# A change to a kernel

A Trainium2 kernel in Tile. Each change is traced through the code before it is run; then its result is given, and at the end why.

## The inputs

From the reference program:

~~~python
D_MODEL = 1024
BATCH = 1
SEQ = 512
DEPTH = 1
N_HEADS = 8
HEAD_DIM = 128
GDN_WIDTH = N_HEADS * HEAD_DIM
SC_WIDTH = D_MODEL
CONV_W = 3
CHUNK = 64
D_FF = 4 * D_MODEL
LN_EPS = 1e-5
RMS_EPS = 1e-6
L2_EPS = 1e-6
DEEPNORM_ALPHA = (2 * DEPTH) ** 0.25
DEEPNORM_BETA = (8 * DEPTH) ** -0.25
IN_SPLITS = (3 * GDN_WIDTH,
             GDN_WIDTH,
             2 * N_HEADS,
             2 * N_HEADS,
             SC_WIDTH,
             SC_WIDTH,
             SC_WIDTH,
             D_MODEL,
             D_MODEL)
IN_COLS = sum(IN_SPLITS)
kernel_name = 'hybrid_gdn_shortconv_deepnorm_encoder'
_drawn_inputs = setup_inputs
def setup_inputs(seed: int = 0) -> dict:
    key = jax.random.key(seed)
    ks = jax.random.split(key, 20)
    f32 = jnp.float32
    nrm = lambda k, shape, s: jax.random.normal(k, shape, f32) * s
    x = jax.random.normal(ks[0], (BATCH, SEQ, D_MODEL), f32)
    w_in = nrm(ks[1], (DEPTH, D_MODEL, IN_COLS), D_MODEL ** -0.5)
    conv_qkv = nrm(ks[2], (DEPTH, CONV_W, 3 * GDN_WIDTH), CONV_W ** -0.5)
    a_log = jnp.log(jax.random.uniform(ks[3], (DEPTH, 2, N_HEADS), f32, 1.0, 16.0))
    dt = jnp.exp(jax.random.uniform(ks[4], (DEPTH, 2, N_HEADS), f32,
                                    math_log(1e-3), math_log(1e-1)))
    dt_bias = dt + jnp.log(-jnp.expm1(-dt))
    gdn_norm_w = 1.0 + nrm(ks[5], (DEPTH, HEAD_DIM), 0.02)
    w_o_gdn = nrm(ks[6], (DEPTH, GDN_WIDTH, D_MODEL), GDN_WIDTH ** -0.5)
    conv_sc = nrm(ks[7], (DEPTH, CONV_W, SC_WIDTH), CONV_W ** -0.5)
    w_o_sc = nrm(ks[8], (DEPTH, SC_WIDTH, D_MODEL), SC_WIDTH ** -0.5)
    w_out = nrm(ks[9], (DEPTH, D_MODEL, D_MODEL), DEEPNORM_BETA * D_MODEL ** -0.5)
    ln1_g = 1.0 + nrm(ks[10], (DEPTH, D_MODEL), 0.02)
    ln1_b = nrm(ks[11], (DEPTH, D_MODEL), 0.02)
    w_up = nrm(ks[12], (DEPTH, D_MODEL, D_FF), D_MODEL ** -0.5)
    b_up = nrm(ks[13], (DEPTH, D_FF), 0.02)
    w_down = nrm(ks[14], (DEPTH, D_FF, D_MODEL), DEEPNORM_BETA * D_FF ** -0.5)
    b_down = nrm(ks[15], (DEPTH, D_MODEL), 0.02)
    ln2_g = 1.0 + nrm(ks[16], (DEPTH, D_MODEL), 0.02)
    ln2_b = nrm(ks[17], (DEPTH, D_MODEL), 0.02)
    return {'x': x, 'w_in': w_in, 'conv_qkv': conv_qkv, 'a_log': a_log, 'dt_bias': dt_bias,
            'gdn_norm_w': gdn_norm_w, 'w_o_gdn': w_o_gdn, 'conv_sc': conv_sc, 'w_o_sc': w_o_sc,
            'w_out': w_out, 'ln1_g': ln1_g, 'ln1_b': ln1_b, 'w_up': w_up, 'b_up': b_up,
            'w_down': w_down, 'b_down': b_down, 'ln2_g': ln2_g, 'ln2_b': ln2_b}
def setup_inputs(seed=0):
    import zlib
    import numpy as np
    out = dict(_drawn_inputs(seed))
    spreads = {}
    factors = {'gdn_norm_w': 22.599,
     'ln1_g': 2.792,
     'ln1_b': 2.751,
     'b_up': 4.773,
     'b_down': 18.726,
     'ln2_g': 8.122,
     'ln2_b': 8.191}
    for name, (base, spread) in spreads.items():
        noise = np.random.default_rng([zlib.crc32(name.encode()), seed]).standard_normal(out[name].shape)
        drawn = base * np.exp(spread * noise) if base else spread * noise
        out[name] = jnp.asarray(drawn.astype(out[name].dtype))
    for name, factor in factors.items():
        out[name] = (out[name] * factor).astype(out[name].dtype)
    return out
~~~

## The kernel

This version passes the check below. Parts that the changes do not touch are left out, as marked.

~~~python
# ... lines 1 to 4 stand in the diff
from concourse.masks import make_identity
from concourse._compat import with_exitstack
F32 = mybir.dt.float32
F32R = mybir.dt.float32r
I32 = mybir.dt.int32
AF = mybir.ActivationFunctionType
ALU = mybir.AluOpType
AX = mybir.AxisListType
P = 128
NT = 512
D = 1024
KT = D // P
NH = 8
NCH = 4
DFF = 4096
KF = DFF // P
TT = NT // P
ALPHA = 2.0 ** 0.25
# ... lines 23 to 28 stand in the diff
    ctx: ExitStack,
    tc: tile.TileContext,
    xT: bass.AP,
    x: bass.AP,
    w_in: bass.AP,
    w_ab: bass.AP,
    cw_qkv: bass.AP,
# ... lines 36 to 50 left out
    diag: bass.AP,
    out: bass.AP,
):
    nc = tc.nc
    act = nc.scalar.activation
    tt = nc.vector.tensor_tensor
    stt = nc.vector.scalar_tensor_tensor
    cons = ctx.enter_context(tc.tile_pool(name="cons", bufs=1))
    wpool = ctx.enter_context(tc.tile_pool(name="wpool", bufs=2))
    slab = ctx.enter_context(tc.tile_pool(name="slab", bufs=1))
    psum = ctx.enter_context(tc.tile_pool(name="psum", bufs=1, space=bass.MemoryType.PSUM))
    dram = ctx.enter_context(tc.tile_pool(name="dram", bufs=1, space=bass.MemoryType.DRAM))
    def ps(kind, name, shape=(P, NT)):
        return psum.tile(list(shape), F32, tag=kind, name=name, bufs={"m": 2, "g": 2, "l": 1, "s": 2, "o": 1}[kind])
# ... lines 65 to 87 stand in the diff
    wab = gnear.tile([P, KT, 32], F32, tag="lx", name="wab", bufs=2)
    wabs = gnear.tile([P, KT, 64], F32R, tag="dec", name="wabs", bufs=1)
    ones = cons.tile([P, P], F32, name="ones")
    nc.vector.memset(ones, 1.0)
    warm = ps("l", "warm")
    for i in range(10):
        nc.tensor.matmul(warm[:, :P], ones, ones, start=True, stop=True)
    first = {}
    def load_first(blk, half):
        if half == 0:
            first[blk] = (wpool.tile([P, KT * P], F32, tag="raw", name=f"raw_in{blk}", bufs=3),
                          *(wpool.tile([P, KT * P], F32R, tag=t, name=f"{t}_in{blk}") for t in ("wh", "wl")))
        c = slice(half * 4 * P, (half + 1) * 4 * P)
        raw, wh, wl = (t[:, c] for t in first[blk])
        nc.sync.dma_start(out=raw, in_=w_in[blk][:, c])
        split(wh, wl, raw)
    nc.sync.dma_start(out=wab, in_=w_ab)
    split(wabs[:, :, :32], wabs[:, :, 32:], wab)
    for k in range(KT):
        xr = slab.tile([P, NT], F32, tag="C", name=f"xr{k}", bufs=8)
        nc.sync.dma_start(out=xr, in_=xT[k])
        split(xh[k], xl[k], xr, nc.gpsimd if k == 3 else None)
        if k in FIRST:
            load_first(*FIRST[k])
    ident = cons.tile([P, P], F32, name="ident")
    make_identity(nc, ident)
    tri, madd = [], []
    for d in range(2):
        t = cons.tile([P, P], F32, name=f"tri{d}")
        m = cons.tile([P, P], F32, name=f"madd{d}")
        sg = 1 if d == 0 else -1
        nc.gpsimd.affine_select(out=t, in_=ones, pattern=[[sg, P]], compare_op=ALU.is_ge,
                                fill=0.0, base=0, channel_multiplier=-sg)
        nc.gpsimd.memset(m, 0.0)
        nc.gpsimd.affine_select(out=m, in_=m, pattern=[[sg, P]], compare_op=ALU.is_ge,
# ... lines 123 to 132 stand in the diff
    nc.sync.dma_start(out=cws, in_=cw_sc)
    alog = cons.tile([P, 16], F32, name="alog")
    nc.sync.dma_start(out=alog, in_=a_log.partition_broadcast(P))
    dtb = cons.tile([P, 16], F32, name="dtb")
    nc.sync.dma_start(out=dtb, in_=dt_bias.partition_broadcast(P))
    nw = cons.tile([P, 1], F32, name="nw")
    nc.sync.dma_start(out=nw, in_=norm_w)
    nwn = cons.tile([P, 1], F32, name="nwn")
    nc.vector.tensor_scalar(out=nwn, in0=nw, scalar1=-(128.0 ** 0.5), scalar2=None, op0=ALU.mult)
    bup = cons.tile([P, KF], F32, name="bup")
    nc.sync.dma_start(out=bup, in_=b_up)
    epsl = cons.tile([P, 1], F32, name="epsl")
    nc.vector.memset(epsl, LN_EPS)
# ... lines 146 to 151 stand in the diff
        for o, wk, xk in parts if k == 0 else parts[::-1]:
            nc.tensor.matmul(o, wk, xk, start=(k == 0 and xk is xh[0]), stop=(k == KT - 1 and xk is xh[k]))
    abT = gnear.tile([64, NT], F32, tag="lx", name="abT", bufs=2)
    nc.vector.tensor_copy(out=abT, in_=pab[:64])
    id2 = cons.tile([64, 32], F32, name="id2")
    for i in range(2):
        nc.vector.tensor_copy(out=id2[32 * i:32 * i + 32], in_=ident[32 * i:32 * i + 32, 32 * i:32 * i + 32])
    pabt = ps("g", "pabt")
    for c in range(NCH):
        nc.tensor.matmul(pabt[:, c * 32:(c + 1) * 32], abT[:, c * P:(c + 1) * P], id2, start=True, stop=True)
    ab = cons.tile([P, NCH, 32], F32, name="ab")
    nc.vector.tensor_copy(out=ab, in_=pabt[:, :NCH * 32].rearrange("p (c j) -> p c j", j=32))
    def sm(name, shape=(P, NCH, 16)):
        return cons.tile(list(shape), F32, name=name)
    scr = gnear.tile([P, 8, NCH, 16], F32, tag="dec", name="scr", bufs=1)
    av = scr[:, 0]
    tt(out=av, in0=ab[:, :, 0:16], in1=dtb.unsqueeze(1).broadcast_to([P, NCH, 16]), op=ALU.add)
    ea = sm("ea", (P, 16))
    act(out=ea, in_=alog, func=AF.Exp)
# ... lines 171 to 177 stand in the diff
    zz = scr[:, 4]
    tt(out=zz, in0=ex, in1=den, op=ALU.mult)
    z2 = scr[:, 5]
    tt(out=z2, in0=zz, in1=zz, op=ALU.mult)
    pl = scr[:, 6]
    nc.vector.tensor_scalar(out=pl, in0=z2, scalar1=2.0 / 17.0, scalar2=2.0 / 15.0, op0=ALU.mult, op1=ALU.add)
    tt(out=pl, in0=pl, in1=z2, op=ALU.mult)
    for j in (13, 11, 9, 7, 5, 3):
        stt(out=pl, in0=pl, scalar=2.0 / j, in1=z2, op0=ALU.add, op1=ALU.mult)
    stt(out=pl, in0=pl, scalar=2.0, in1=zz, op0=ALU.add, op1=ALU.mult)
    stt(out=pl, in0=av, scalar=0.0, in1=pl, op0=ALU.max, op1=ALU.add)
    gg = sm("gg", (P, 2, NCH, 8))
    for d in range(2):
        stt(out=gg[:, d], in0=pl[:, :, 8 * d:8 * d + 8], scalar=-1.0,
            in1=ea[:, 8 * d:8 * d + 8].unsqueeze(1).broadcast_to([P, NCH, 8]), op0=ALU.mult, op1=ALU.mult)
    be = sm("be", (P, 2, NCH, 8))
    for d in range(2):
        act(out=be[:, d], in_=ab[:, :, 16 + 8 * d:24 + 8 * d], func=AF.Exp, scale=-1.0)
    nc.vector.tensor_scalar(out=be, in0=be, scalar1=1.0, scalar2=None, op0=ALU.add)
    nc.vector.reciprocal(out=be, in_=be)
    nc.vector.tensor_scalar(out=be, in0=be, scalar1=-1.0, scalar2=None, op0=ALU.mult)
    pgc = ps("g", "pgc")
# ... lines 200 to 203 left out
    gc = sm("gc", (P, 2, NCH, 8))
    gcf = gc.rearrange("p d c h -> p (d c h)")
    nc.vector.tensor_copy(out=gcf, in_=pgc[:, 0:64])
    egc = sm("egc", (P, 2, NCH, 8))
    act(out=egc.rearrange("p d c h -> p (d c h)"), in_=gcf, func=AF.Exp)
    egl = sm("egl", (P, 2, NCH, 8))
    act(out=egl.rearrange("p d c h -> p (d c h)"), in_=pgc[:, 64:128], func=AF.Exp)
    ekd = sm("ekd", (P, 2, NCH, 8))
    ekdf = ekd.rearrange("p d c h -> p (d c h)")
    tt(out=ekdf, in0=pgc[:, 64:128], in1=gcf, op=ALU.subtract)
    act(out=ekdf, in_=ekdf, func=AF.Exp)
    pgt = ps("g", "pgt")
    nc.tensor.transpose(pgt[:64, :P], gcf, ident)
    gct = sm("gct", (64, P))
# ... lines 218 to 273 stand in the diff
        nc.vector.tensor_reduce(out=sq4, in_=q2t.rearrange("p (c b f) -> p b c f", b=4, f=32), axis=AX.X, op=ALU.add)
        sqd = dram.tile([4, 32, 4, NCH], F32, tag="sqd", name=f"sqd{h}", bufs=2)
        nc.sync.dma_start(out=sqd.rearrange("a t b c -> (a t) b c"), in_=sq4)
# ... lines 277 to 309 stand in the diff
                cs = slice(c * P, (c + 1) * P)
# ... lines 311 to 374 stand in the diff
            for c in range(NCH):
                for a in range(nq):
                    o = a ^ 1
# ... lines 378 to 383 stand in the diff
                for a in range(nq):
                    o = a ^ 1
                    nc.tensor.matmul(pyv[sl[a], c, :], x_[sl[o], c, :], N[sl[o], a % 2, c, sl[o]], start=True, stop=True)
            for a in range(nq):
                o = a ^ 1
                if a % 2 == 0:
                    nc.vector.tensor_copy(out=N[sl[a], 0, :, sl[o]], in_=pyv[sl[a]])
                else:
                    act(out=N[sl[a], 1, :, sl[o]], in_=pyv[sl[a]], func=AF.Copy)
        def inv32(a, c):
# ... lines 394 to 437 stand in the diff
    def gdn_end(h, ss, ot):
        so = gdn.tile([P, NCH], F32, tag="so", name=f"so{h}", bufs=2)
# ... lines 440 to 471 stand in the diff
        h = late.tile([P, KT, NT], F32R, tag="BH", name=f"{name}h", bufs=1)
        l = late.tile([P, KT, NT], F32R, tag="BL", name=f"{name}l", bufs=1)
        return h, l, [h[:, k, :] for k in range(KT)], [l[:, k, :] for k in range(KT)]
    _, _, sh, sl = pair16("s")
    for c in range(8):
        split(sh[c], sl[c], s32[c])
    yb = []
    for c in range(8):
        pyb = proj(w_o_sc[c], sh, sl, f"osc{c}")
        t = slab.tile([P, NT], F32, tag="C", name=f"yb{c}", bufs=8)
        act(out=t, in_=pyb, func=AF.Copy)
        yb.append(t)
    for c in range(8):
        pgb = proj(w_in[B_GB + c], xh, xl, f"in{B_GB + c}")
        t = slab.tile([P, NT], F32, tag="zt", name=f"sgb{c}", bufs=2)
# ... lines 487 to 493 stand in the diff
    sga = []
    for c in range(8):
        pga = proj(w_in[B_GA + c], xh, xl, f"in{B_GA + c}")
        t = slab.tile([P, NT], F32, tag="D", name=f"sga{c}", bufs=8)
        act(out=t, in_=pga, func=AF.Sigmoid)
        sga.append(t)
    ffn = ctx.enter_context(tc.tile_pool(name="ffn", bufs=1, side="right"))
    lnc = {}
    for nm, src in (("g", ln1_g), ("b", ln1_b), ("bd", b_down)):
        lnc[nm] = ffn.tile([P, D], F32, tag=nm, name=f"ln_{nm}")
        nc.sync.dma_start(out=lnc[nm], in_=src.partition_broadcast(P))
    xs = []
    for t in range(TT):
        xt_ = ffn.tile([P, D], F32, tag="xs", name=f"xs{t}", bufs=4)
        nc.sync.dma_start(out=xt_, in_=x[t])
        xs.append(xt_)
    mh = [slab.tile([P, NT], F32R, tag="A", name=f"mh{c}", bufs=16) for c in range(8)]
    ml = [slab.tile([P, NT], F32R, tag="A", name=f"ml{c}", bufs=16) for c in range(8)]
    for c in range(8):
        pya = proj(w_o_gdn[c], oh, ol, f"ogd{c}")
        tt(out=sga[c], in0=pya, in1=sga[c], op=ALU.mult)
        nc.gpsimd.tensor_tensor(out=sga[c], in0=sga[c], in1=yb[c], op=ALU.add)
        split(mh[c], ml[c], sga[c])
    def row_stats(y, n, name):
        w = D // n
        st6 = ffn.tile([P, n, 6], F32, tag=f"bn{n}", name=f"bn{name}", bufs=2)
        def part(j):
# ... lines 521 to 530 left out
    def load_w2(src, name):
        raw = wpool.tile([P, D], F32, tag="raw", name=f"raw_{name}", bufs=3)
        nc.sync.dma_start(out=raw, in_=src)
        wh = ffn.tile([P, D], F32R, tag="w2h", name=f"wh_{name}", bufs=4)
        wl = ffn.tile([P, D], F32R, tag="w2l", name=f"wl_{name}", bufs=4)
# ... lines 536 to 555 left out
    def finish1(t, accs):
        y = xs[t]
        part, end = row_stats(y, 2, f"1_{t}")
# ... lines 559 to 563 left out
        stt(out=y, in0=y, scalar=mv[:, 0:1], in1=lnc["g"], op0=ALU.subtract, op1=ALU.mult)
        stt(out=y, in0=y, scalar=rs, in1=lnc["b"], op0=ALU.mult, op1=ALU.add)
# ... lines 566 to 584 left out
        r = slab.tile([P, NT], F32, tag="zt", name=f"r{f}", bufs=2)
# ... lines 586 to 591 left out
    for f in range(HEAD):
        w = load_w(w_up[f], f"up{f}") if f < 2 else load_w2(w_up[f], f"up{f}")
        acc = ps("m" if f % 2 == 0 else "g", f"psup{f}")
# ... lines 595 to 599 left out
    for f in range(HEAD, KF):
        acc = proj(w_up[f], x1h, x1l, f"up{f}", kind="m" if f % 2 == 0 else "g")
# ... lines 602 to 609 left out
            hpair[k] = (wpool.tile([P, 2, NT], F32R, tag="wh", name=f"hh{k}"), wpool.tile([P, 2, NT], F32R, tag="wl", name=f"hl{k}"))
# ... lines 611 to 614 left out
    def finish2(t, accs):
# ... lines 616 to 618 left out
        part, end = row_stats(y, n, f"2_{t}")
# ... lines 620 to 641 left out
def _layout(x, w_in, conv_qkv, a_log, dt_bias, gdn_norm_w, w_o_gdn, conv_sc, w_o_sc, w_out,
# ... lines 643 to 645 left out
    def blocks(w):
        n = w.shape[1] // P
        return c(w.reshape(KT, P, n, P).transpose(2, 1, 0, 3)).reshape(n, P, KT * P)
    w = w_in[0]
    return {
        "xT": c(x[0].T).reshape(KT, P, NT),
        "x": c(x[0]).reshape(TT, P, D),
        "w_in": blocks(np.concatenate([w[:, :4096], w[:, 4128:]], axis=1)),
        "w_ab": c(w[:, 4096:4128].reshape(KT, P, 32).transpose(1, 0, 2)),
        "cw_qkv": c(conv_qkv[0].reshape(3, 24, P).transpose(2, 1, 0)),
        "a_log": c(a_log[0]).reshape(16),
        "dt_bias": c(dt_bias[0]).reshape(16),
        "norm_w": c(gdn_norm_w[0]).reshape(P, 1),
        "w_o_gdn": blocks(w_o_gdn[0]),
        "cw_sc": c(conv_sc[0].reshape(3, 8, P).transpose(2, 1, 0)),
        "w_o_sc": blocks(w_o_sc[0]),
        "w_out": c(w_out[0]).reshape(KT, P, D),
        "ln1_g": c(ln1_g[0]),
        "ln1_b": c(ln1_b[0]),
        "w_up": blocks(w_up[0]),
        "b_up": c(b_up[0].reshape(KF, P).T),
        "w_down": c(w_down[0]).reshape(KF, P, D),
# ... lines 668 to 674 stand in the diff
    import concourse.bacc as bacc
    from concourse.bass_utils import run_bass_kernel_spmd
    nc = bacc.Bacc("TRN2", target_bir_lowering=False, num_devices=1)
    arrays, args = {}, []
    for name, a in _layout(**{k: np.asarray(v) for k, v in inputs.items()}).items():
        arrays[f"in_{name}"] = a
        args.append(nc.dram_tensor(f"in_{name}", a.shape, mybir.dt.from_np(a.dtype), kind="ExternalInput").ap())
    args.append(nc.dram_tensor("out_y", (TT, P, D), F32, kind="ExternalOutput").ap())
# ... lines 683 to 685 left out
    return r.results[0]["out_y"].reshape(1, NT, D)
~~~

## The check

Each version is built for the chip and then run in the instruction-level simulator with its race detector on. The run must end, and the outputs must be finite and agree with the reference within bounds. A version can fail by a data race, a semaphore race, a deadlock, NaN or inf, wrong values, a read of memory that it has not written, or a refusal by the build. The simulator fills memory that was never written with NaN and refuses most reads of bytes that still belong to an earlier tile. Tile gives a tile its slot at its first write; tiles of one tag take their slots in the order in which the code first writes them, while other ready work may be reordered; a deadlock over slots is found when the kernel is built. The race detector takes semaphore waits and drains, with what follows from them, as order. Queue order serves between TensorE's matmuls and transposes, except in the row-tile case below; on another engine it does not order a compute instruction's write after an earlier compute instruction's read, whatever the distance. It also counts as data races, when nothing orders them, two engines on one PSUM bank and 32-partition quadrant, reads included; two matmuls from different row tiles of one tiling mode into one bank and quadrant; and two Pool instructions in which different Q7 cores both read or both write the same 16 partitions, the cores being counted from each operand's start partition. A wait on an engine's compute instruction covers its earlier compute instructions. Most reads of SBUF or PSUM bytes last written under another tensor's name are refused, padding included.

## Change 1, to the kernel above

~~~diff
--- before.py
+++ after.py
@@ -1,4 +1,4 @@
-from contextlib import ExitStack
+from contextlib import ExitStack, nullcontext
 import concourse.bass as bass
 import concourse.tile as tile
 from concourse import mybir
@@ -23,6 +23,27 @@
 LN_EPS = 1e-5
 NEG = -1e30
 FIRST = {0: (8, 0), 1: (8, 1), 3: (0, 0), 5: (0, 1)}
+REST = (7, 3, 2, 3, 2, 3, 2, 5, 4)
+BEGIN0 = (0, 6, 7, 8, 9, 11, 13, 14, 14, 14, 15, 17, 19, 21, 25, 25)
+KEYS0 = 4
+BEGIN = (0, 4, 5, 6, 7, 9, 16, 20, 21, 21, 22, -17, -15, -13, -9, -9)
+KEYS = 13
+MID = (2, 3, 4, 5, 6, 7, 8, 9, 10, 11, 12, 13, 14, 15, 16, 17, 18, 26, 32, 33, 34, 37, 39)
+MID0 = tuple(range(37, 53)) + (53, 62, 66, 67, 69, 73, 76)
+FAR = (0, 0, 2, 4, 4, 6, 9, 11, 11, 13, 16, 18, 20, 23, 24, 26, 34)
+SPLIT_AT = 1
+LOW_AFTER = 2
+CONV = ((1, 2, 2), (1, 2, 2), (1, 2, 2), (2, 2))
+SC = (1, 1, 1)
+Z = (0, 0)
+SUB_POOL = True
+QL_POOL = False
+RS_POOL = True
+KT_BUFS = 3
+WL_POOL = ()
+MANUAL = {mybir.EngineType.PE, mybir.EngineType.DVE, mybir.EngineType.Activation, mybir.EngineType.Pool}
+Y_BUFS = 3
+RG = 4
 B_Q, B_K, B_V, B_Z, B_SB, B_SC, B_SX, B_GA, B_GB = (8 * i for i in range(9))
 @with_exitstack
 def kernel_body(
@@ -65,23 +86,58 @@
     def split(hi, lo, src, lo_eng=None):
         act(out=hi, in_=src, func=AF.Copy)
         (lo_eng or nc.vector).tensor_tensor(out=lo, in0=src, in1=hi.bitcast(F32), op=ALU.subtract)
-    def load_w(src, name):
+    def load_raw(src, name):
         raw = wpool.tile([P, KT * P], F32, tag="raw", name=f"raw_{name}", bufs=3)
         nc.sync.dma_start(out=raw, in_=src)
+        return raw
+    def split_w(raw, name):
         wh = wpool.tile([P, KT * P], F32R, tag="wh", name=f"wh_{name}")
         wl = wpool.tile([P, KT * P], F32R, tag="wl", name=f"wl_{name}")
+        pool = name.startswith("in") and int(name[2:]) % 8 in WL_POOL
+        def low():
+            with tc.high_priority():
+                (nc.gpsimd if pool else nc.vector).tensor_tensor(out=wl, in0=raw, in1=wh.bitcast(F32), op=ALU.subtract)
         with tc.high_priority():
-            split(wh, wl, raw, nc.gpsimd if name.startswith("in") and int(name[2:]) % 2 else None)
+            act(out=wh, in_=raw, func=AF.Copy)
+        later(LOW_AFTER, low)
         return wh, wl
-    def proj(src, mh, ml, name, kind="m", w=None):
+    def load_w(src, name):
+        return split_w(load_raw(src, name), name)
+    loads, splits = [], []
+    clock, pending = [None], []
+    def later(steps, fn):
+        if clock[0] is None:
+            fn()
+        else:
+            pending.append((clock[0] + steps, fn))
+    def tick():
+        clock[0] += 1
+        for item in [p for p in pending if p[0] <= clock[0]]:
+            pending.remove(item)
+            item[1]()
+    def proj_steps(src, mh, ml, name, kind="m", w=None):
         wh, wl = w or load_w(src, name)
         acc = ps(kind, f"ps_{name}")
         for k in range(KT):
+            if k == 0 and loads:
+                loads.pop(0)()
+            if k == SPLIT_AT and splits:
+                splits.pop(0)()
             c = slice(k * P, (k + 1) * P)
             nc.tensor.matmul(acc, wh[:, c], mh[k], start=(k == 0), stop=False)
             nc.tensor.matmul(acc, wh[:, c], ml[k], start=False, stop=False)
             nc.tensor.matmul(acc, wl[:, c], mh[k], start=False, stop=(k == KT - 1))
+            if k != KT - 1:
+                yield
         return acc
+    def run(steps):
+        while True:
+            try:
+                next(steps)
+            except StopIteration as e:
+                return e.value
+    def proj(*a, **kw):
+        return run(proj_steps(*a, **kw))
     gnear = tc.alloc_tile_pool(name="gnear", bufs=1)
     xh = [slab.tile([P, NT], F32R, tag="A", name=f"xh{k}", bufs=16) for k in range(KT)]
     xl = [slab.tile([P, NT], F32R, tag="A", name=f"xl{k}", bufs=16) for k in range(KT)]
@@ -123,10 +179,12 @@
                                 fill=NEG, base=0, channel_multiplier=-sg)
         tri.append(t)
         madd.append(m)
-    dmask = cons.tile([P, 8, 32], F32, name="dmask")
-    dadd = cons.tile([P, 8, 32], F32, name="dadd")
+    dmask = cons.tile([P, 32], F32, name="dmask")
+    for a in range(4):
+        q = slice(32 * a, 32 * a + 32)
+        nc.vector.tensor_scalar(out=dmask[q], in0=ident[q, q], scalar1=-1.0, scalar2=1.0, op0=ALU.mult, op1=ALU.add)
+    dadd = cons.tile([32 * RG, 32 // RG, 32], F32, name="dadd")
     nc.sync.dma_start(out=dadd, in_=diag)
-    nc.vector.tensor_scalar(out=dmask, in0=dadd, scalar1=-1.0, scalar2=1.0, op0=ALU.mult, op1=ALU.add)
     cwq = cons.tile([P, 24, 3], F32, name="cwq")
     nc.sync.dma_start(out=cwq, in_=cw_qkv)
     cws = cons.tile([P, 8, 3], F32, name="cws")
@@ -146,6 +204,8 @@
     s32 = [None] * NH
     on = [slab.tile([P, NT], F32, tag="D", name=f"on{h}", bufs=8) for h in range(NH)]
     gdn = tc.alloc_tile_pool(name="gdn", bufs=1, side="right")
+    urgent = ExitStack()
+    urgent.enter_context(tc.high_priority())
     pab = ps("g", "pab")
     for k in range(KT):
         parts = [(pab[:64], wabs[:, k, :], xh[k]), (pab[:32], wabs[:, k, :32], xl[k])]
@@ -171,7 +231,7 @@
     na = scr[:, 1]
     stt(out=na, in0=av, scalar=-1.0, in1=av, op0=ALU.mult, op1=ALU.max)
     ex = scr[:, 2]
-    act(out=ex, in_=na, func=AF.Exp, scale=-1.0)
+    after = act(out=ex, in_=na, func=AF.Exp, scale=-1.0)
     den = scr[:, 3]
     nc.vector.tensor_scalar(out=den, in0=ex, scalar1=2.0, scalar2=None, op0=ALU.add)
     nc.vector.reciprocal(out=den, in_=den)
@@ -218,56 +278,107 @@
     nc.vector.tensor_copy(out=gct, in_=pgt[:64, :P])
     gcd = dram.tile([64, P], F32, name="gcd")
     nc.sync.dma_start(out=gcd, in_=gct)
+    urgent.close()
     gcd_v = gcd.rearrange("(d c h) t -> h (d c) t", d=2, c=NCH)
     mt = gnear.tile([P, NCH, 64], F32, tag="mt", name="mt", bufs=1)
     nc.gpsimd.memset(mt, 0.0)
-    def conv(y, acc, w, eng_src):
-        act(out=y, in_=eng_src, func=AF.Copy, scale=w[:, 1:2])
-        stt(out=y[:, 1:NT], in0=acc[:, 0:NT - 1], scalar=w[:, 0:1], in1=y[:, 1:NT], op0=ALU.mult, op1=ALU.add)
-        stt(out=y[:, 0:NT - 1], in0=acc[:, 1:NT], scalar=w[:, 2:3], in1=y[:, 0:NT - 1], op0=ALU.mult, op1=ALU.add)
+    def conv(y, acc, w, when, then=None):
+        def middle():
+            act(out=y, in_=acc, func=AF.Copy, scale=w[:, 1:2])
+            later(when[1], taps)
+        def taps():
+            stt(out=y[:, 1:NT], in0=acc[:, 0:NT - 1], scalar=w[:, 0:1], in1=y[:, 1:NT], op0=ALU.mult, op1=ALU.add)
+            stt(out=y[:, 0:NT - 1], in0=acc[:, 1:NT], scalar=w[:, 2:3], in1=y[:, 0:NT - 1], op0=ALU.mult, op1=ALU.add)
+            if then:
+                later(when[2], then)
+        later(when[0], middle)
     def qkv_head(h):
-        y = gdn.tile([P, 3, NT], F32, tag="y", name=f"y{h}", bufs=4)
+        y = gdn.tile([P, 3, NT], F32, tag="y", name=f"y{h}", bufs=Y_BUFS)
+        ys[h] = y
         for j, blk in enumerate((B_K + h, B_Q + h, B_V + h)):
-            acc = proj(w_in[blk], xh, xl, f"in{blk}", w=first[blk][1:] if blk in first else None)
-            with tc.high_priority():
-                conv(y[:, j, :], acc, cwq[:, blk, :], acc)
-        for j in range(3):
-            act(out=y[:, j], in_=y[:, j], func=AF.Silu)
-        return y
+            acc = yield from proj_steps(w_in[blk], xh, xl, f"in{blk}", w=first[blk][-2:])
+            def silu(j=j):
+                with tc.issue_after(after.ins) if h == 0 else nullcontext():
+                    act(out=y[:, j], in_=y[:, j], func=AF.Silu)
+            conv(y[:, j, :], acc, cwq[:, blk, :], CONV[j], silu)
+            if j < 2:
+                yield
     def sc_block(c):
-        pc = proj(w_in[B_SC + c], xh, xl, f"in{B_SC + c}")
+        pc = yield from proj_steps(w_in[B_SC + c], xh, xl, f"in{B_SC + c}", w=first.get(B_SC + c))
         u = gnear.tile([P, NT], F32, tag="u", name=f"u{c}", bufs=1)
-        act(out=u, in_=pc, func=AF.Copy)
-        px = proj(w_in[B_SX + c], xh, xl, f"in{B_SX + c}")
-        tt(out=u, in0=px, in1=u, op=ALU.mult)
+        later(SC[0], lambda: act(out=u, in_=pc, func=AF.Copy))
+        yield
+        px = yield from proj_steps(w_in[B_SX + c], xh, xl, f"in{B_SX + c}", w=first.get(B_SX + c))
+        later(SC[1], lambda: tt(out=u, in0=px, in1=u, op=ALU.mult))
         s = slab.tile([P, NT], F32, tag="C", name=f"s{c}", bufs=8)
-        conv(s, u, cws[:, c, :], u)
-        pb = proj(w_in[B_SB + c], xh, xl, f"in{B_SB + c}")
-        tt(out=s, in0=pb, in1=s, op=ALU.mult)
+        conv(s, u, cws[:, c, :], CONV[3])
+        yield
+        pb = yield from proj_steps(w_in[B_SB + c], xh, xl, f"in{B_SB + c}", w=first.get(B_SB + c))
+        later(SC[2], lambda: tt(out=s, in0=pb, in1=s, op=ALU.mult))
         s32[c] = s
     def rsqrt(v, name):
+        eng = nc.gpsimd if RS_POOL else nc.vector
         y = gdn.tile([P, NCH], F32, tag=f"nry{name[0]}", name=f"nry{name}", bufs=2)
         t = gdn.tile([P, NCH], F32, tag=f"nrt{name[0]}", name=f"nrt{name}", bufs=2)
         nc.vector.tensor_scalar(out=t.bitcast(I32), in0=v.bitcast(I32), scalar1=1, scalar2=None, op0=ALU.logical_shift_right)
         nc.vector.tensor_scalar(out=y.bitcast(I32), in0=t.bitcast(I32), scalar1=-1.0, scalar2=float(0x5F3759DF),
                                 op0=ALU.mult, op1=ALU.add)
         for _ in range(3):
-            tt(out=t, in0=y, in1=y, op=ALU.mult)
-            stt(out=t, in0=t, scalar=-0.5, in1=v, op0=ALU.mult, op1=ALU.mult)
-            stt(out=y, in0=t, scalar=1.5, in1=y, op0=ALU.add, op1=ALU.mult)
+            eng.tensor_tensor(out=t, in0=y, in1=y, op=ALU.mult)
+            eng.tensor_tensor(out=t, in0=t, in1=v, op=ALU.mult)
+            eng.tensor_scalar(out=t, in0=t, scalar1=-0.5, scalar2=1.5, op0=ALU.mult, op1=ALU.add)
+            eng.tensor_tensor(out=y, in0=t, in1=y, op=ALU.mult)
         return y
-    def gdn_local(h, qk):
+    def gdn_keys(h):
+        qk = ys[h]
         pk = ps("g", f"pk{h}")
         for c in range(NCH):
             nc.tensor.transpose(pk[:, c * P:(c + 1) * P], qk[:, 0, c * P:(c + 1) * P], ident)
-        kt = gdn.tile([P, NCH, P], F32, tag="kt", name=f"kt{h}", bufs=2)
+        kt = gdn.tile([P, NCH, P], F32, tag="kt", name=f"kt{h}", bufs=KT_BUFS)
         act(out=kt.rearrange("p c d -> p (c d)"), in_=pk, func=AF.Copy)
         ss = gdn.tile([P, 2, NCH], F32, tag="ss", name=f"ss{h}", bufs=3)
         sqj = gdn.tile([P, P], F32, tag="sqj", name=f"sqj{h}", bufs=1)
         for c in range(NCH):
             act(out=sqj, in_=kt[:, c, :], func=AF.Square, accum_out=ss[:, 0, c:c + 1])
+        heads[h] = qk, kt, ss
+        yield
+    heads = {}
+    def gdn_local(h):
+        grow = gdn.tile([P, 2 * NCH, P], F32, tag="grow", name=f"grow{h}", bufs=3)
+        nc.sync.dma_start(out=grow, in_=gcd_v[h].partition_broadcast(P))
+        yield
+        dec = gnear.tile([P, 2 * NCH, P], F32, tag="dec", name=f"dec{h}", bufs=1)
+        for c in range(NCH):
+            for d in range(2):
+                stt(out=dec[:, d * NCH + c, :], in0=grow[:, d * NCH + c, :], scalar=gc[:, d, c, h:h + 1], in1=madd[d],
+                    op0=ALU.subtract, op1=ALU.add)
+            yield
+        act(out=dec, in_=dec, func=AF.Exp)
+        act(out=grow, in_=grow, func=AF.Exp)
+        yield
+        qk, kt, ss = heads[h]
+        nc.vector.tensor_scalar(out=ss[:, 0], in0=ss[:, 0], scalar1=1e-6, scalar2=None, op0=ALU.add)
+        rk2 = gdn.tile([P, NCH], F32, tag="rk2", name=f"rk2{h}", bufs=2)
+        nc.vector.reciprocal(out=rk2, in_=ss[:, 0, :])
+        nbr = gdn.tile([P, 2, NCH], F32, tag="nbr", name=f"nbr{h}", bufs=2)
+        tt(out=nbr, in0=be[:, :, :, h], in1=rk2.unsqueeze(1).broadcast_to([P, 2, NCH]), op=ALU.mult)
+        nbk = gdn.tile([P, 2, NCH], F32, tag="nbk", name=f"nbk{h}", bufs=3)
+        tt(out=nbk, in0=nbr, in1=ekd[:, :, :, h], op=ALU.mult)
+        tt(out=dec, in0=dec, in1=nbr.rearrange("p d c -> p (d c)").unsqueeze(2).broadcast_to([P, 2 * NCH, P]), op=ALU.mult)
+        yield
+        qh = gnear.tile([P, 2, NT], F32R, tag="qh", name=f"qh{h}", bufs=1)
+        ql = gnear.tile([P, 2, NT], F32R, tag="ql", name=f"ql{h}", bufs=1)
+        act(out=qh, in_=qk[:, 0:2], func=AF.Copy)
+        yield
+        tt(out=ql, in0=qk[:, 0:2], in1=qh.bitcast(F32), op=ALU.subtract)
+        yield
         q2 = gnear.tile([P, NT], F32, tag="lx", name=f"q2{h}", bufs=2)
         nc.gpsimd.tensor_tensor(out=q2, in0=qk[:, 1, :], in1=qk[:, 1, :], op=ALU.mult)
+        qd = grow.rearrange("p (d c) t -> p d c t", d=2)
+        nc.gpsimd.tensor_tensor(
+            out=qd, in0=qd,
+            in1=qk[:, 1, :].rearrange("p (c t) -> p c t", t=P).unsqueeze(1).broadcast_to([P, 2, NCH, P]), op=ALU.mult)
+        yield
         q2t = gnear.tile([P, NT], F32, tag="lx", name=f"q2t{h}", bufs=2)
         nc.vector.transpose(out=q2t, in_=q2)
         sq4 = gdn.tile([P, 4, NCH], F32, tag="sq4", name=f"sq4{h}", bufs=2)
@@ -277,33 +388,9 @@
         sqp = gdn.tile([P, 4, NCH], F32, tag="sqp", name=f"sqp{h}", bufs=2)
         for b in range(4):
             nc.sync.dma_start(out=sqp[32 * b:32 * b + 32], in_=sqd.rearrange("a t b c -> b t a c")[b])
-        nc.vector.tensor_reduce(out=ss[:, 1, :], in_=sqp.rearrange("p a c -> p c a"), axis=AX.X, op=ALU.add)
-        nc.vector.tensor_scalar(out=ss[:, 0], in0=ss[:, 0], scalar1=1e-6, scalar2=None, op0=ALU.add)
-        nc.vector.tensor_scalar(out=ss[:, 1], in0=ss[:, 1], scalar1=1e-6, scalar2=None, op0=ALU.add)
-        rk = rsqrt(ss[:, 0, :], f"k{h}")
-        nrm = gdn.tile([P, NCH], F32, tag="nrm", name=f"nrm{h}", bufs=2)
-        tt(out=nrm, in0=ss[:, 0, :], in1=rk, op=ALU.mult)
-        rk2 = gdn.tile([P, NCH], F32, tag="rk2", name=f"rk2{h}", bufs=2)
-        nc.vector.reciprocal(out=rk2, in_=ss[:, 0, :])
-        nbr = gdn.tile([P, 2, NCH], F32, tag="nbr", name=f"nbr{h}", bufs=2)
-        tt(out=nbr, in0=be[:, :, :, h], in1=rk2.unsqueeze(1).broadcast_to([P, 2, NCH]), op=ALU.mult)
-        nbk = gdn.tile([P, 2, NCH], F32, tag="nbk", name=f"nbk{h}", bufs=3)
-        tt(out=nbk, in0=nbr, in1=ekd[:, :, :, h], op=ALU.mult)
-        grow = gdn.tile([P, 2 * NCH, P], F32, tag="grow", name=f"grow{h}", bufs=3)
-        nc.sync.dma_start(out=grow, in_=gcd_v[h].partition_broadcast(P))
-        dec = gnear.tile([P, 2 * NCH, P], F32, tag="dec", name=f"dec{h}", bufs=1)
-        for d in range(2):
-            for c in range(NCH):
-                stt(out=dec[:, d * NCH + c, :], in0=grow[:, d * NCH + c, :], scalar=gc[:, d, c, h:h + 1], in1=madd[d],
-                    op0=ALU.subtract, op1=ALU.add)
-        act(out=dec, in_=dec, func=AF.Exp)
-        nc.vector.tensor_tensor(out=dec, in0=dec, in1=nbr.rearrange("p d c -> p (d c)").unsqueeze(2)
-                                .broadcast_to([P, 2 * NCH, P]), op=ALU.mult)
-        qh = gnear.tile([P, 2, NT], F32R, tag="qh", name=f"qh{h}", bufs=1)
-        ql = gnear.tile([P, 2, NT], F32R, tag="ql", name=f"ql{h}", bufs=1)
-        split(qh, ql, qk[:, 0:2], nc.gpsimd)
         na_ = gdn.tile([P, 2, 2, NCH, P], F32, tag="na", name=f"na{h}", bufs=2)
         for g2 in range(2):
+            yield
             pg = ps("g", f"pg{h}_{g2}")
             for cc in range(2):
                 c = 2 * g2 + cc
@@ -311,64 +398,74 @@
                 for i, (l_, r_) in enumerate(((qh, qh), (qh, ql), (ql, qh))):
                     nc.tensor.matmul(pg[:, cc * 256:(cc + 1) * 256], l_[:, 0, cs], r_[:, 0:2, cs], start=(i == 0), stop=(i == 2))
             pgv = pg.rearrange("p (c j t) -> p j c t", c=2, j=2)
-            for d in range(2):
-                for j in range(2):
+            for j in range(2):
+                for d in range(2):
                     tt(out=na_[:, d, j, 2 * g2:2 * g2 + 2, :], in0=pgv[:, j],
                        in1=dec[:, d * NCH + 2 * g2:d * NCH + 2 * g2 + 2, :], op=ALU.mult)
         N = na_[:, :, 0]
+        yield
+        dg = gnear.tile([P, 2, NCH, 32], F32, tag="dg", name=f"dg{h}", bufs=2)
+        xd = dram.tile([8, 4, 32, 32], F32, tag="xd", name=f"xd{h}", bufs=2)
+        xo = dram.tile([8, 4, 32, 32], F32, tag="xo", name=f"xo{h}", bufs=2)
+        for a in range(4):
+            q = slice(32 * a, 32 * a + 32)
+            act(out=dg[q, 0], in_=N[q, 0, :, q], func=AF.Copy)
+            nc.vector.transpose(out=dg[q, 1], in_=N[q, 1, :, q])
+        dgf = dg.rearrange("p d c j -> p (d c) j")
+        tt(out=dgf, in0=dgf, in1=dmask.unsqueeze(1).broadcast_to([P, 8, 32]), op=ALU.mult)
+        nc.sync.dma_start(out=xd.rearrange("x a i j -> (a i) x j"), in_=dgf)
+        X = gnear.tile([32 * RG, 32 // RG, 32], F32, tag="X", name=f"X{h}", bufs=1)
+        Nb = gnear.tile([32 * RG, 32, 32], F32, tag="Nb", name=f"Nb{h}", bufs=1)
+        for g in range(RG):
+            nc.sync.dma_start(out=Nb.rearrange("(b g) i j -> g b (i j)", g=RG)[g],
+                              in_=xd.rearrange("x a i j -> (x a) (i j)"))
+            nc.sync.dma_start(out=X.rearrange("(b g) r j -> g b r j", g=RG)[g],
+                              in_=xd.rearrange("x a (r g) j -> g (x a) r j", g=RG)[g])
+        yield
         pv = ps("g", f"pv{h}")
         for c in range(NCH):
             nc.tensor.transpose(pv[:, c * P:(c + 1) * P], qk[:, 2, c * P:(c + 1) * P], ident)
         vt = gdn.tile([P, NCH, P], F32, tag="vt", name=f"vt{h}", bufs=2)
         act(out=vt.rearrange("p c d -> p (c d)"), in_=pv, func=AF.Copy)
-        dg = gnear.tile([P, 2, NCH, 32], F32, tag="dg", name=f"dg{h}", bufs=2)
-        xd = dram.tile([4, 8, 32, 32], F32, tag="xd", name=f"xd{h}", bufs=2)
-        xo = dram.tile([4, 8, 32, 32], F32, tag="xo", name=f"xo{h}", bufs=2)
-        for a in range(4):
-            q = slice(32 * a, 32 * a + 32)
-            act(out=dg[q, 0], in_=N[q, 0, :, q], func=AF.Copy)
-            nc.vector.transpose(out=dg[q, 1], in_=N[q, 1, :, q])
-            nc.sync.dma_start(out=xd[a].rearrange("x i j -> i x j"), in_=dg[q].rearrange("p d c j -> p (d c) j"))
-        X = gnear.tile([P, 8, 32], F32, tag="X", name=f"X{h}", bufs=1)
-        Nb = gnear.tile([P, 32, 32], F32, tag="Nb", name=f"Nb{h}", bufs=1)
-        for g in range(4):
-            nc.sync.dma_start(out=X.rearrange("(b g) r j -> g b r j", g=4)[g],
-                              in_=xd.rearrange("a x (r g) j -> g (a x) r j", g=4)[g])
-            nc.sync.dma_start(out=Nb.rearrange("(b g) i j -> g b (i j)", g=4)[g],
-                              in_=xd.rearrange("a x i j -> (a x) (i j)"))
+        yield
+        rk = rsqrt(ss[:, 0, :], f"k{h}")
+        nrm = gdn.tile([P, NCH], F32, tag="nrm", name=f"nrm{h}", bufs=2)
+        nc.gpsimd.tensor_tensor(out=nrm, in0=ss[:, 0, :], in1=rk, op=ALU.mult)
         nc.gpsimd.tensor_tensor(out=vt, in0=vt, in1=nrm.unsqueeze(2).broadcast_to([P, NCH, P]), op=ALU.mult)
-        act(out=grow, in_=grow, func=AF.Exp)
-        qd = grow.rearrange("p (d c) t -> p d c t", d=2)
-        nc.gpsimd.tensor_tensor(
-            out=qd, in0=qd,
-            in1=qk[:, 1, :].rearrange("p (c t) -> p c t", t=P).unsqueeze(1).broadcast_to([P, 2, NCH, P]), op=ALU.mult)
-        tt(out=X, in0=X, in1=dmask, op=ALU.mult)
-        tmp = gnear.tile([P, 8 * 31], F32, tag="xt", name=f"xt{h}", bufs=1)
-        for k in range(1, 31):
-            n, r = 31 - k, (k + 3) // 4
-            t = tmp[:, :r * n].rearrange("p (i j) -> p i j", j=n)
-            tt(out=t, in0=X[:, 0:r, k:k + 1].broadcast_to([P, r, n]),
-               in1=Nb[:, k:k + 1, k + 1:32].broadcast_to([P, r, n]), op=ALU.mult)
-            tt(out=X[:, 0:r, k + 1:32], in0=X[:, 0:r, k + 1:32], in1=t, op=ALU.add)
-        tt(out=X, in0=X, in1=dadd, op=ALU.add)
-        for g in range(4):
-            nc.sync.dma_start(out=xo.rearrange("a x (r g) j -> g (a x) r j", g=4)[g],
-                              in_=X.rearrange("(b g) r j -> g b r j", g=4)[g])
+        yield
+        sub = (nc.gpsimd if SUB_POOL and h else nc.vector).tensor_tensor
+        tmp = gnear.tile([32 * RG, 512], F32, tag="xt", name=f"xt{h}", bufs=1)
+        np_, Q = 15, 32 * RG
+        t = tmp[:, :np_ * 32].rearrange("p (m j) -> p m j", j=32)
+        along = Nb.rearrange("p i j -> p (i j)")[:, 34:34 + 66 * (np_ - 1) + 1:66]
+        sub(out=t, in0=along.unsqueeze(2).broadcast_to([Q, np_, 32]), in1=Nb[:, 2:31:2, :], op=ALU.mult)
+        sub(out=Nb[:, 1:30:2, :], in0=Nb[:, 1:30:2, :], in1=t, op=ALU.add)
+        for k in range(1, 31, 2):
+            yield
+            n, r = 31 - k, (k + RG) // RG
+            t = tmp[:, :r * 2 * n].rearrange("p (i m j) -> p i m j", m=2, j=n)
+            sub(out=t, in0=X[:, 0:r, k:k + 2].unsqueeze(3).broadcast_to([Q, r, 2, n]),
+               in1=Nb[:, k:k + 2, k + 1:32].unsqueeze(1).broadcast_to([Q, r, 2, n]), op=ALU.mult)
+            for m in range(2):
+                sub(out=X[:, 0:r, k + 1:32], in0=X[:, 0:r, k + 1:32], in1=t[:, :, m], op=ALU.add)
+        sub(out=X, in0=X, in1=dadd, op=ALU.add)
+        for g in range(RG):
+            nc.sync.dma_start(out=xo.rearrange("x a (r g) j -> g (x a) r j", g=RG)[g],
+                              in_=X.rearrange("(b g) r j -> g b r j", g=RG)[g])
+        yield
         U = gnear.tile([P, 2, NCH, 32], F32, tag="U", name=f"U{h}", bufs=1)
-        for a in range(4):
-            nc.sync.dma_start(out=U[32 * a:32 * a + 32].rearrange("p d c j -> p (d c) j"),
-                              in_=xo[a].rearrange("x i j -> i x j"))
+        nc.sync.dma_start(out=U.rearrange("p d c j -> p (d c) j"), in_=xo.rearrange("x a i j -> (a i) x j"))
+        nc.vector.tensor_reduce(out=ss[:, 1, :], in_=sqp.rearrange("p a c -> p c a"), axis=AX.X, op=ALU.add)
+        nc.vector.tensor_scalar(out=ss[:, 1], in0=ss[:, 1], scalar1=1e-6, scalar2=None, op0=ALU.add)
+        yield
         qs = [slice(32 * a, 32 * a + 32) for a in range(4)]
-        for a in range(4):
-            nc.vector.tensor_copy(out=N[qs[a], 0, :, qs[a]], in_=U[qs[a], 0])
-            nc.vector.transpose(out=N[qs[a], 1, :, qs[a]], in_=U[qs[a], 1])
+        U2 = gnear.tile([P, NCH, 32], F32, tag="U2", name=f"U2{h}", bufs=1)
         nc.vector.transpose(out=mt[qs[0], :, 0:32], in_=U[qs[0], 0])
-        nc.vector.transpose(out=mt[qs[1], :, 32:64], in_=U[qs[1], 0])
+        nc.vector.transpose(out=U2[qs[2]], in_=U[qs[2], 0])
         act(out=mt[qs[2], :, 0:32], in_=U[qs[2], 1], func=AF.Copy)
         act(out=mt[qs[3], :, 32:64], in_=U[qs[3], 1], func=AF.Copy)
-        U2 = gnear.tile([P, NCH, 32], F32, tag="U2", name=f"U2{h}", bufs=1)
-        nc.vector.transpose(out=U2[qs[2]], in_=U[qs[2], 0])
-        def level(w, nq, first_, nm):
+        def level(w, nq, first_, nm, then=None):
+            yield
             px_ = ps("l", f"px{nm}_{h}")
             pxv = px_[:, :NCH * w].rearrange("p (c t) -> p c t", t=w)
             sl = [slice(w * a, w * a + w) for a in range(nq)]
@@ -378,6 +475,10 @@
                     nc.tensor.matmul(pxv[sl[o], c, :], N[sl[a], a % 2, c, sl[o]], first_(a, c), start=True, stop=True)
             x_ = gnear.tile([P, NCH, w], F32, tag=f"lx{w}", name=f"lx{nm}_{h}", bufs=1)
             act(out=x_, in_=pxv, func=AF.Copy)
+            if then:
+                yield
+                then()
+            yield
             py_ = ps("l", f"py{nm}_{h}")
             pyv = py_[:, :NCH * w].rearrange("p (c t) -> p c t", t=w)
             for c in range(NCH):
@@ -394,44 +495,62 @@
             if a % 2:
                 return U[qs[a], 1, c, :]
             return mt[qs[0], c, 0:32] if a == 0 else U2[qs[2], c, :]
-        level(32, 4, inv32, "a")
+        def diagonals():
+            for a in range(4):
+                nc.vector.tensor_copy(out=N[qs[a], 0, :, qs[a]], in_=U[qs[a], 0])
+                nc.vector.transpose(out=N[qs[a], 1, :, qs[a]], in_=U[qs[a], 1])
+        yield from level(32, 4, inv32, "a", diagonals)
+        nc.vector.transpose(out=mt[qs[1], :, 32:64], in_=U[qs[1], 0])
         nc.vector.transpose(out=mt[qs[1], :, 0:32], in_=N[qs[0], 0, :, 32:64])
         nc.vector.transpose(out=mt[qs[2], :, 32:64], in_=N[qs[3], 1, :, 64:96])
-        level(64, 2, lambda a, c: mt[64 * a:64 * a + 64, c, :], "b")
+        yield from level(64, 2, lambda a, c: mt[64 * a:64 * a + 64, c, :], "b")
         return h, qk, kt, vt, N, na_[:, :, 1], qd, nbk, ss
     def gdn_scan(h, qk, kt, vt, W, AT, qd, nbk, ss):
         po = ps("o", f"po{h}")
         S = [None, None]
         first = True
         for i in range(NCH):
-            for d in range(2):
-                c = i if d == 0 else NCH - 1 - i
-                cs = slice(c * P, (c + 1) * P)
-                pc = ps("s", f"pc{h}_{d}_{c}")
-                if i == 0:
-                    R = vt[:, c, :]
-                else:
-                    nc.tensor.matmul(pc[:, 0:P], qk[:, 0, cs], S[d], start=True, stop=True)
-                    R = gdn.tile([P, P], F32, tag="R", name=f"R{h}_{d}_{c}", bufs=2)
-                    stt(out=R, in0=pc[:, 0:P], scalar=egc[:, d, c, h:h + 1], in1=vt[:, c, :], op0=ALU.mult, op1=ALU.add)
-                nc.tensor.matmul(pc[:, P:2 * P], W[:, d, c, :], R, start=True, stop=True)
-                vh = gdn.tile([P, P], F32, tag="vh", name=f"vh{h}_{d}_{c}", bufs=4)
-                act(out=vh, in_=pc[:, P:2 * P], func=AF.Copy)
-                if i != NCH - 1:
+            chunk = (i, NCH - 1 - i)
+            kds = []
+            if i != NCH - 1:
+                for d, c in enumerate(chunk):
                     kd = gdn.tile([P, P], F32, tag="kd", name=f"kd{h}_{d}_{c}", bufs=4)
                     act(out=kd, in_=kt[:, c, :], func=AF.Copy, scale=nbk[:, d, c:c + 1])
-                    nc.tensor.matmul(pc[:, 2 * P:3 * P], kd, vh, start=True, stop=True)
+                    kds.append(kd)
+                yield
+            pcs, vhs, Rs = [], [], []
+            for d, c in enumerate(chunk):
+                pcs.append(ps("s", f"pc{h}_{d}_{c}"))
+                Rs.append(vt[:, c, :])
+            if i:
+                for d, c in enumerate(chunk):
+                    nc.tensor.matmul(pcs[d][:, 0:P], qk[:, 0, c * P:(c + 1) * P], S[d], start=True, stop=True)
+                    Rs[d] = gdn.tile([P, P], F32, tag="R", name=f"R{h}_{d}_{c}", bufs=2)
+                    stt(out=Rs[d], in0=pcs[d][:, 0:P], scalar=egc[:, d, c, h:h + 1], in1=vt[:, c, :], op0=ALU.mult, op1=ALU.add)
+                for d, c in enumerate(chunk):
+                    nc.tensor.matmul(po[:, c * P:(c + 1) * P], qd[:, d, c, :], S[d], start=False, stop=False, skip_group_check=True)
+                yield
+            for d, c in enumerate(chunk):
+                nc.tensor.matmul(pcs[d][:, P:2 * P], W[:, d, c, :], Rs[d], start=True, stop=True)
+                vh = gdn.tile([P, P], F32, tag="vh", name=f"vh{h}_{d}_{c}", bufs=4)
+                act(out=vh, in_=pcs[d][:, P:2 * P], func=AF.Copy)
+                vhs.append(vh)
+            yield
+            if i != NCH - 1:
+                for d, c in enumerate(chunk):
+                    ds = pcs[d][:, 2 * P:3 * P]
+                    nc.tensor.matmul(ds, kds[d], vhs[d], start=True, stop=True)
                     Sn = gdn.tile([P, P], F32, tag="S", name=f"S{h}_{d}_{c}", bufs=4)
                     if i == 0:
-                        act(out=Sn, in_=pc[:, 2 * P:3 * P], func=AF.Copy)
+                        act(out=Sn, in_=ds, func=AF.Copy)
                     else:
-                        stt(out=Sn, in0=S[d], scalar=egl[:, d, c, h:h + 1], in1=pc[:, 2 * P:3 * P], op0=ALU.mult, op1=ALU.add)
-                nc.tensor.matmul(po[:, cs], AT[:, d, c, :], vh, start=first, stop=False, skip_group_check=True)
+                        stt(out=Sn, in0=S[d], scalar=egl[:, d, c, h:h + 1], in1=ds, op0=ALU.mult, op1=ALU.add)
+                    S[d] = Sn
+            for d, c in enumerate(chunk):
+                nc.tensor.matmul(po[:, c * P:(c + 1) * P], AT[:, d, c, :], vhs[d], start=first, stop=False, skip_group_check=True)
                 first = False
-                if i != 0:
-                    nc.tensor.matmul(po[:, cs], qd[:, d, c, :], S[d], start=False, stop=False, skip_group_check=True)
-                if i != NCH - 1:
-                    S[d] = Sn
+            if i != NCH - 1:
+                yield
         ot = gdn.tile([P, NCH, P], F32, tag="ot", name=f"ot{h}", bufs=1)
         act(out=ot.rearrange("p c d -> p (c d)"), in_=po, func=AF.Copy)
         return h, ss, ot
@@ -440,32 +559,93 @@
         sqj = gdn.tile([P, P], F32, tag="sqo", name=f"sqo{h}", bufs=1)
         for c in range(NCH):
             act(out=sqj, in_=ot[:, c, :], func=AF.Square, accum_out=so[:, c:c + 1])
+        yield
         stt(out=so, in0=ss[:, 1, :], scalar=128.0 * 128.0 * 1e-6, in1=so, op0=ALU.mult, op1=ALU.add)
         ro = rsqrt(so, f"o{h}")
-        tt(out=ot, in0=ot, in1=ro.unsqueeze(2).broadcast_to([P, NCH, P]), op=ALU.mult)
+        nc.gpsimd.tensor_tensor(out=ot, in0=ot, in1=ro.unsqueeze(2).broadcast_to([P, NCH, P]), op=ALU.mult)
+        yield
         pt = ps("s", f"pot{h}")
         for c in range(NCH):
             nc.tensor.transpose(pt[:, c * P:(c + 1) * P], ot[:, c, :], ident)
         act(out=on[h], in_=pt, func=AF.Copy, scale=nwn)
     def z_block(c):
-        pz = proj(w_in[B_Z + c], xh, xl, f"in{B_Z + c}")
+        pz = yield from proj_steps(w_in[B_Z + c], xh, xl, f"in{B_Z + c}", w=first.get(B_Z + c))
         zt = slab.tile([P, NT], F32, tag="zt", name=f"zt{c}", bufs=2)
-        act(out=zt, in_=pz, func=AF.Silu)
-        nc.gpsimd.tensor_tensor(out=on[c], in0=zt, in1=on[c], op=ALU.mult)
-    done = None
-    for h in range(NH):
-        qk = qkv_head(h)
-        if h > 1:
-            sc_block(h - 2)
-        new = gdn_scan(*gdn_local(h, qk))
-        if done:
-            gdn_end(*done)
-        done = new
-    gdn_end(*done)
-    for c in (6, 7):
-        sc_block(c)
-    for c in range(7):
-        z_block(c)
+        later(Z[0], lambda: act(out=zt, in_=pz, func=AF.Silu))
+        later(Z[1], lambda: nc.gpsimd.tensor_tensor(out=on[c], in0=zt, in1=on[c], op=ALU.mult))
+    ys = [None] * NH
+    near = {h: None for h in range(NH)}
+    state = {}
+    def blocks(kind, c):
+        return {"qkv": (B_K + c, B_Q + c, B_V + c), "sc": (B_SC + c, B_SX + c, B_SB + c), "z": (B_Z + c,)}[kind]
+    rest = [("sc", c) for c in range(8)] + [("z", c) for c in range(7)]
+    others = [blk for what in rest for blk in blocks(*what)]
+    assert sum(REST) == len(others)
+    order = list(blocks("qkv", 0))
+    for h in range(NH + 1):
+        if h + 1 < NH:
+            order += blocks("qkv", h + 1)
+        order += [others.pop(0) for _ in range(REST[h])]
+    raws = {}
+    for blk in order[2:]:
+        def load(blk=blk):
+            raws[blk] = load_raw(w_in[blk], f"in{blk}")
+        def halve(blk=blk):
+            first[blk] = split_w(raws.pop(blk), f"in{blk}")
+        loads.append(load)
+        splits.append(halve)
+    splits.insert(0, lambda: None)
+    def local(h):
+        state[h] = yield from gdn_local(h)
+    def scan_end(h):
+        done = yield from gdn_scan(*state[h])
+        yield
+        yield from gdn_end(*done)
+    def filler(part):
+        for kind, c in part:
+            yield from {"qkv": qkv_head, "sc": sc_block, "z": z_block}[kind](c)
+            yield
+    def step(g):
+        try:
+            next(g)
+            return True
+        except StopIteration:
+            return False
+    run(filler([("qkv", 0)]))
+    fill = filler(rest)
+    with tc.manual_schedule(engines=MANUAL):
+        clock[0] = 0
+        mid = local(0)
+        for h in range(NH + 1):
+            own = filler([("qkv", h + 1)]) if h + 1 < NH else None
+            far = scan_end(h - 1) if h else None
+            new = local(h + 1) if h + 1 < NH else None
+            L = KT * (REST[h] + (3 if own else 0))
+            for u in range(L):
+                if h == 0:
+                    if u == KEYS0:
+                        run(gdn_keys(0))
+                    for _ in range(BEGIN0.count(u)):
+                        step(mid)
+                for _ in range(FAR.count(u) if far else 0):
+                    step(far)
+                for _ in range((MID if h else MID0).count(u) if mid else 0):
+                    step(mid)
+                if new:
+                    v = u if h else u - L + 40
+                    if v == KEYS:
+                        run(gdn_keys(h + 1))
+                    for _ in range(BEGIN.count(u - L) + (BEGIN.count(v) if v >= 0 else 0)):
+                        step(new)
+                step(own if own and u < 3 * KT else fill)
+                tick()
+            for g in (mid, far):
+                if g:
+                    run(g)
+            mid = new
+        while pending:
+            tick()
+    clock[0] = None
     gnear.release()
     late = tc.alloc_tile_pool(name="late", bufs=1)
     def pair16(name):
@@ -487,7 +667,7 @@
         act(out=t, in_=pgb, func=AF.Sigmoid)
         nc.gpsimd.tensor_tensor(out=yb[c], in0=t, in1=yb[c], op=ALU.mult)
     _, _, oh, ol = pair16("o")
-    z_block(7)
+    run(z_block(7))
     for c in range(8):
         split(oh[c], ol[c], on[c])
     gdn.release()
@@ -668,7 +848,7 @@
         "b_down": c(b_down[0]),
         "ln2_g": c(ln2_g[0]),
         "ln2_b": c(ln2_b[0]),
-        "diag": np.tile(np.eye(32, dtype=np.float32).reshape(8, 4, 32).transpose(1, 0, 2), (32, 1, 1)),
+        "diag": np.tile(np.eye(32, dtype=np.float32).reshape(32 // RG, RG, 32).transpose(1, 0, 2), (32, 1, 1)),
     }
 def kernel(**inputs):
     import numpy as np
~~~

### Trace

1. Hunks in order.
- Import of `nullcontext`; schedule constants, `RG = 4`.
- `load_w` becomes `load_raw` + `split_w`, with `later`/`tick`, `proj_steps`. Tags raw (3), wh and wl (2), PSUM "m" (2).
- `dmask` becomes [128,32], built from `ident`; `dadd` keeps its size.
- `urgent` priority around the gate setup; `after` names an Exp.
- `conv`, `qkv_head`, `sc_block` deferred; y bufs 4 to 3.
- `rsqrt` iterations move to Pool.
- `gdn_keys` and `gdn_local` become generators; kt bufs 3; xd/xo re-laid as [8,4,32,32]; the 32x32 solve takes two columns a step.
- `level`, `gdn_scan`, `gdn_end`, `z_block` become generators; a `manual_schedule` driver replaces the head loop; `diag` depends on RG.

2. Weight pipeline. `order[0:2]` is blocks 8 and 0, which `FIRST` loads. `loads` starts at `order[2]`, and `splits.insert(0, lambda: None)` delays splits by one. Block 0 loads order[2], its split is a dummy; block 1 splits order[2] and loads order[3]; block 2 uses order[2]. In general block n splits n+1 at k=1 and `low` fires at the end of its step 2, before block n+1 reads wl. Blocks number 24+31=55; `sum(REST)`=7+3+2+3+2+3+2+5+4=31, so the assert holds. Loads number 53, splits 54, so both lists are empty before `z_block(7)`. wh for n+1 takes the slot of n-1, whose matmuls are already written. Raw has at most n+2, n+1 and n live: three. `order` puts own qkv before the rest, as `step(own if own and u < 3 * KT else fill)` does; each block takes exactly 8 steps (7 yields in `proj_steps`, one after).

3. Does a deferred reader of an accumulator come after the reuse of its slot? For `CONV[0]` = (1,2,2): a block ending at u=7 gets the middle tap at the end of u=7, outer taps at the end of 9, silu at the end of 11. The slot's next user starts at u=16. For sc: u's multiply is at t+1, `conv` with (2,2) at t+2 and t+4, and pb's multiply at least eight steps after u's. `when[2]` is not evaluated without `then`. Z uses delay 0. Every reader precedes the reuse in code.

4. Does the local part read y too early? Keys at u=13 need only K, ready after 11. The local segments: 1 grow load, 2-5 dec, 6 exps, 7 norms, 8 qh, 9 ql, 10 q2/qd, 11 to the first `yield` of the g2 loop. `BEGIN` gives 0,4,5,6,7,9,16,20,21,21,22. Segment 7 at 16 follows keys at 13; segment 8 at 20 follows Q's silu at the end of 19. Then L-17..L-9 give segments 12 to 16; pv at L-9 is 31 or more (L is at least 40 when a new head exists), after V's silu at 27. For h=0, `v = u - L + 40` with L=80 shifts this to 40 onward; keys of head 1 at 53. Head 0 was run with `clock[0]` None, so everything was immediate, and KEYS0=4 precedes segment 7 at 13.

5. MID has 23 entries. Segment 17 is the pre-combination, 18-32 the fifteen pair steps, 33 the U load, 34 transposes, 35-39 the two levels: 23. Any remainder is run by `run(g)`, so `state[h]` exists before the scan. FAR has 17: scan segments, then `gdn_end`. Period 8 has L=32, so entry 34 is covered by `run(far)`.

6. Pair solve algebra. With column k+1 not yet updated, X[k+2:] needs X[k](N[k]+N[k,k+1]N[k+1]) + X[k+1]N[k+1]. `along` starts at 34 = row 1, column 2, step 66 gives (3,4), the last (29,30) at 958. `Nb[:, 2:31:2]` and `Nb[:, 1:30:2]` have 15 rows each: matches `np_`. At column k+1 the second product is X[k+1]*Nb[k+1,k+1]; this must be zero. Does Nb have a zero diagonal? The mask now multiplies `dgf` before the store to xd, so both X and Nb load it masked. `dmask[q]` is 1 minus the identity on each quadrant: closed. Rows: k=1, r=5//4=1 covers rows 0-3, rows 0 and 1 needed; k=15, r=4 covers 0-15; k=29, r=8, n=2, covers all. Rows past k have zero in columns below the diagonal, since `NEG` made exp zero. tmp: 480 at the pre-step, at most 144 afterwards (k=13: 4*2*18), below 512. The t product is finished before either add, so X[:,k+1] is read old. Operands have three free dims, like the four-dim `qd` multiply in the passing code; all are SBUF, so legal on Pool.

7. Layouts. `(a i)` in xd has strides 1024 and 32, so it merges into 128 partitions. Nb and X put block (x a) on partitions b*4+g, X with row r*4+g; `diag` reshape(8,4,32).transpose(1,0,2) matches. xo is read by the inverse map, and x = d*4+c equals U's (d c). All bytes of X, Nb and U are filled before use.

8. `rsqrt` on Pool: y², times v, times -0.5 plus 1.5, times y: the same Newton step. All Pool operands start at partition 0 over 128 partitions, so each core stays on its own sixteen. The Trainium skill (PSUM page) bars GpSimd from PSUM; vt, ot, zt, kt-derived and grow operands are SBUF.

9. Rotation. y_h is last read by scan h in period h+1, where y_{h+2} is written; y_{h+3} comes in period h+2: three suffice. kt, ss, grow and nbk live the same span with 3. na has 2: na_{h+2} is first written at L-17 in period h+1, which is u=23 when L=40; na_h's last AT read is the 14th scan segment, FAR's 14th entry, also u=23. Does the write come first? In the loop `step(far)` precedes `step(new)`, and the ot segment holds those AT matmuls: closed, with no slack. vt_{h+2} at L-9=31 is after R's last read. X, Nb: last used at u=18, reloaded at L-13=27 or later; head 0 ends at 52, head 1 loads at 67. The sqp, dec, qh and U tags also close in code order. As every slot reuse follows its last reader in code, in-order queues form no cycle.

10. Grow is read by all dec segments before its own Exp; qd multiplies afterwards. `mt[qs[1], :, 32:64]` moved after level a: `inv32` reads mt only in quadrant 0, and level b follows the write. `diagonals` writes N's diagonal blocks after px and before py, which reads them. Row tile a writes `sl[o]` alone, so within a level no bank and quadrant has two row tiles; px and py share a bank but an ACT read stands between.

11. Scan: `start=first` only on the first AT matmul; the Trainium skill (PSUM page) says it clears the bank's bits, so i=1's qd matmul on columns 1 and 2 overwrites, then AT adds. qd uses S before `S[d] = Sn`. pcs of step i are read before step i+1 writes their slots. z0-z2 run in period 7, z3-z6 in 8; on[6] is written in period 7.

12. Space: y gives back 6 KiB, kt adds 2, xt 1, dmask shrinks; net lower. `tc.manual_schedule` and `after.ins` rest on builder behaviour not printed; `after` precedes head 0's silus, so the edge points backward.

13. Forecast: no fault found. The riskiest access is the na rewrite at u=23, closed by the far step standing before the new one; the next is the pair solve, closed by masking before the xd store. A pass is expected.

Verdict before the run: it passes the check (chance of passing: 85 in 100).

### Result

The version passed the check.

## Why change 1 passed

A near version deadlocked:

~~~text
DeadlockException: Deadlock detected!
Tile raw_in20_2278 (needed by I-2279, InstDMACopy from kernel.py::91) is waiting for a slot of tag 'raw' of pool 'wpool' (bufs=3); all of that tag's slots are held by raw_in12_2021, raw_in35_1910, raw_in4_2147.
Tile na3_1983 (needed by I-2002, InstTensorTensor from kernel.py::403) is waiting for a slot of tag 'na' of pool 'gdn' (bufs=2); all of that tag's slots are held by na1_895, na2_1390.
Tile grow5_2867 (needed by I-2868, InstDMACopy from kernel.py::348) is waiting for a slot of tag 'grow' of pool 'gdn' (bufs=3); all of that tag's slots are held by grow2_1121, grow3_1714, grow4_2274.
[cut]
~~~

From that version to this one:

~~~diff
--- before.py
+++ after.py
@@ -31,5 +31,5 @@
 MID = (2, 3, 4, 5, 6, 7, 8, 9, 10, 11, 12, 13, 14, 15, 16, 17, 18, 26, 32, 33, 34, 37, 39)
 MID0 = tuple(range(37, 53)) + (53, 62, 66, 67, 69, 73, 76)
-FAR = (0, 0, 2, 2, 4, 6, 9, 9, 11, 13, 16, 18, 20, 23, 24, 26, 34)
+FAR = (0, 0, 2, 4, 4, 6, 9, 11, 11, 13, 16, 18, 20, 23, 24, 26, 34)
 SPLIT_AT = 1
 LOW_AFTER = 2
@@ -628,7 +628,7 @@
                     for _ in range(BEGIN0.count(u)):
                         step(mid)
-                if far and u in FAR:
+                for _ in range(FAR.count(u) if far else 0):
                     step(far)
-                if mid and u in (MID if h else MID0):
+                for _ in range((MID if h else MID0).count(u) if mid else 0):
                     step(mid)
                 if new:
~~~

The tightest place is `na_`, tag "na" with two slots. In period 2, `REST[2]` is 2, so L = 40 and na3 is first written at L-17, u=23. Its slot is na1's, last read by the AT matmuls in scan segment 14.

The loop `for _ in range(FAR.count(u) if far else 0):` honours FAR's repeated entries. The fourteenth entry is then 23, and `step(far)` stands before `step(new)`. Both the reads and what feeds them are therefore queued ahead of na3's write.

The near version tested `if far and u in FAR:`. FAR has 17 entries but 14 distinct values, so only eleven segments had run by u=23. Segment 12 came at 24 and segment 14 at 34. Segment 12 holds the vector `stt(out=Rs[d], ...)`, which would sit behind na3's blocked write on the same engine, while the AT matmuls wait for what R produces. The message names this directly: na3 waits while na1 and na2 hold the tag. The raw and grow waits are likely consequences.

The deciding rule comes from the code and the message: a slot's release must not depend on work queued behind the write that waits for it. That `manual_schedule` keeps vector order is likely; its body is not printed.

On a chip. No chip run of this version is shown, and a pass in the simulator leaves that open.

The trace in hindsight. Step 9 decided it: it set segment 14 at FAR's fourteenth entry, u=23, against na's rewrite at the same u, closed by the far step standing first. It assumed repeated entries are counted; step 5 gave FAR 17 entries without naming the `count` loop that makes them work.

One false number, in step 9: "last used at u=18". Segment 32, with X's last read by the xo transfer, is `MID`'s sixteenth entry, u=17; u=18 is the U load. The conclusion stands, since the reload is at 27 or later.

Step 12 left `manual_schedule` and `after.ins` to unseen builder code; the pass settles that both build and run here.

To carry over. When a hand-written schedule lists repeated steps, count how many segments really run before each slot's rewrite. Check that the old tile's last reader, and whatever feeds it, is not queued behind that rewrite on the same engine.
